# A change to a kernel

A Trainium2 kernel in raw Bass. Each change is traced through the code before it is run; then its result is given, and at the end why.

## The inputs

From the reference program:

~~~python
D_MODEL = 1024
BATCH = 1
SEQ = 512
DEPTH = 1
DEC_BATCH = 1
DEC_SEQ = 1024
PAST_LEN = 128
H_RET = 8
DK_RET = 64
DV_RET = 64
RET_CHUNK = 128
H_MLA = 4
MLA_Q_RANK = 256
MLA_KV_RANK = 128
MLA_NOPE = 128
MLA_ROPE = 64
MLA_V = 128
Q_BLOCK = 128
ROPE_BASE = 10000.0
D_MIX = H_RET * DV_RET + H_MLA * MLA_V
D_IN = 2 * H_RET * DK_RET + 2 * H_RET * DV_RET + MLA_Q_RANK + MLA_KV_RANK + MLA_ROPE
N_GROUPS = 4
EXPERTS_PER_GROUP = 8
N_EXPERTS = N_GROUPS * EXPERTS_PER_GROUP
TOP_K = 2
D_EXPERT = 512
MOE_BLOCK = 128
EPS = 1e-6
kernel_name = 'hymba_retnet_mla_hmoe_encoder'
_drawn_inputs = setup_inputs
def setup_inputs(seed: int = 0) -> dict:
    key = jax.random.key(seed)
    ks = jax.random.split(key, 20)
    f32 = jnp.float32
    nrm = lambda k, shape, scale: jax.random.normal(k, shape, f32) * scale
    base_decay = -(5.0 + jnp.arange(H_RET, dtype=f32)) * math.log(2.0)
    return {
        'x_prompt': nrm(ks[0], (BATCH, SEQ, D_MODEL), 1.0),
        'x_sample': nrm(ks[1], (DEC_BATCH, DEC_SEQ, D_MODEL), 1.0),
        'g_mix': 1.0 + nrm(ks[2], (DEPTH, D_MODEL), 0.01),
        'w_in': nrm(ks[3], (DEPTH, D_MODEL, D_IN), D_MODEL ** -0.5),
        'ret_log_decay': base_decay[None, None, :] + nrm(ks[4], (DEPTH, 2, H_RET), 0.1),
        'ret_gn_g': 1.0 + nrm(ks[5], (DEPTH, H_RET * DV_RET), 0.01),
        'mla_q_norm_g': 1.0 + nrm(ks[6], (DEPTH, MLA_Q_RANK), 0.01),
        'w_q_up': nrm(ks[7], (DEPTH, MLA_Q_RANK, H_MLA * (MLA_NOPE + MLA_ROPE)), MLA_Q_RANK ** -0.5),
        'mla_kv_norm_g': 1.0 + nrm(ks[8], (DEPTH, MLA_KV_RANK), 0.01),
        'w_kv_up': nrm(ks[9], (DEPTH, MLA_KV_RANK, H_MLA * (MLA_NOPE + MLA_V)), MLA_KV_RANK ** -0.5),
        'w_out': nrm(ks[10], (DEPTH, D_MIX, D_MODEL), D_MIX ** -0.5),
        'g_ffn': 1.0 + nrm(ks[11], (DEPTH, D_MODEL), 0.01),
        'w_router_group': nrm(ks[12], (DEPTH, D_MODEL, N_GROUPS), D_MODEL ** -0.5),
        'w_router_expert': nrm(ks[13], (DEPTH, D_MODEL, N_EXPERTS), D_MODEL ** -0.5),
        'w_exp_gate': nrm(ks[14], (DEPTH, N_EXPERTS, D_MODEL, D_EXPERT), D_MODEL ** -0.5),
        'w_exp_up': nrm(ks[15], (DEPTH, N_EXPERTS, D_MODEL, D_EXPERT), D_MODEL ** -0.5),
        'w_exp_down': nrm(ks[16], (DEPTH, N_EXPERTS, D_EXPERT, D_MODEL), D_EXPERT ** -0.5),
        'g_final': 1.0 + nrm(ks[17], (D_MODEL,), 0.01),
    }
def setup_inputs(seed=0):
    import zlib
    import numpy as np
    out = dict(_drawn_inputs(seed))
    spreads = {}
    factors = {'g_mix': 3.03,
     'ret_gn_g': 5.763,
     'mla_q_norm_g': 8.0,
     'mla_kv_norm_g': 7.256,
     'g_ffn': 3.097,
     'g_final': 5.744}
    for name, (base, spread) in spreads.items():
        noise = np.random.default_rng([zlib.crc32(name.encode()), seed]).standard_normal(out[name].shape)
        drawn = base * np.exp(spread * noise) if base else spread * noise
        out[name] = __import__('jax').numpy.asarray(drawn.astype(out[name].dtype))
    for name, factor in factors.items():
        out[name] = (out[name] * factor).astype(out[name].dtype)
    return out
~~~

## The kernel

This version passes the check below. Parts that the changes do not touch are left out, as marked.

~~~python
from contextlib import ExitStack
import numpy as np
import concourse.bass as bass
from concourse import mybir
F32 = mybir.dt.float32
F32R = mybir.dt.float32r
BF16 = mybir.dt.bfloat16
I32 = mybir.dt.int32
U32 = mybir.dt.uint32
ALU = mybir.AluOpType
ACT = mybir.ActivationFunctionType
AX = mybir.AxisListType
P = 128
D = 1024
KD = D // P
SEQS = ((0, 4), (4, 8))
TILES = 12
TOK = TILES * P
HR, DR = 8, 64
RW = HR * DR
HM, NOPE, ROPE, VD = 4, 128, 64, 128
QRANK, KVRANK = 256, 128
CW = QRANK + KVRANK + ROPE
# ... lines 24 to 27 left out
W_QN, W_KT, W_VT, W_QR, W_CAT = 0, 1024, 1536, 2048, 2560
class Steps:
    def __init__(self, eng, sem, per):
        self.eng, self.sem, self.per, self.base, self.n = eng, sem, per, 0, 0
# ... lines 32 to 44 left out
    for half in (0, 1):
        body(0, half, False)
    with eng.Fori(1, tiles // 2 - 1) as r:
        for half in (0, 1):
            body(r, half, False)
    for half in (0, 1):
        body(tiles // 2 - 1, half, half == 1)
def settle_waits(eng, tick):
    eng.sem_inc(tick, 1)
# ... lines 54 to 64 left out
def phase_sem(nc, sems, name):
    sems.append(nc.alloc_semaphore(name))
    return sems[-1]
def phase_project(nc, x_all, w_in, g_mix, g_q, g_kv, rope, ident_d, log_decay, gn_g, dist_d, index_d, span_d, mid, mixT, w_cat, absorb, shared):
    with ExitStack() as ctx:
        def sb(name, shape, dt=F32):
            return ctx.enter_context(nc.sbuf_tensor("a_" + name, shape, dt))
        sems = phase_sems(nc, ctx)
        def sem(name):
            return phase_sem(nc, sems, "a_" + name)
        N = TILES
        NST = 6
        HW = DR // 2
        w_hi = shared[:, 0:3 * KD * 512].rearrange("p (s k n) -> p s k n", s=3, k=KD)
        w_lo_rest = sb("w_lo", [P, 2, KD, 512], F32R)
        w_lo = [shared[:, 3 * KD * 512:4 * KD * 512].rearrange("p (k n) -> p k n", k=KD), w_lo_rest[:, 0], w_lo_rest[:, 1]]
        x_sb = sb("x_sb", [P, 2, D])
        xT_hi, xT_lo = sb("xT_hi", [P, 2, D], F32R), sb("xT_lo", [P, 2, D], F32R)
        late = sb("late", [P, NST, 512])
# ... lines 84 to 95 left out
        ident = sb("ident", [P, P])
        g_col, eps = sb("g_col", [P, KD]), sb("eps", [P, 1])
        index, rate, wk = sb("index", [P, 4]), sb("rate", [P, 2, HR]), sb("wk", [P, 2, HR])
        rate2, dec = sb("rate2", [P, HR]), sb("dec", [P, HR])
        ssq, root, rstd = sb("ssq", [P, N]), sb("root", [P, N]), sb("rstd", [P, N])
# ... lines 101 to 106 left out
        gate = [late[:, i] for i in range(2)]
# ... lines 108 to 110 left out
        junk = early[:, 0:512].bitcast(BF16)
# ... lines 112 to 125 left out
        s_const, s_tabs, s_eps, s_absorb = sem("const"), sem("tabs"), sem("eps"), sem("absorb")
        s_raw, s_raw2 = ([sem(f"{n}{i}") for i in range(NST)] for n in ("raw", "raw2_"))
        s_whi, s_wlo = sem("whi"), sem("wlo")
        s_x = [sem("x0"), sem("x1")]
        s_xt, s_hi, s_lo = sem("xt"), sem("hi"), sem("lo")
        s_sq, s_root, s_rstd = sem("sq"), sem("root"), sem("rstd")
        s_pv, s_vev, s_vm, s_vc = sem("pv"), sem("vev"), sem("vm"), sem("vc")
        s_pk, s_turn, s_krot, s_kw, s_kt, s_ktev = (sem(n) for n in ("pk", "turn", "krot", "kw", "kt", "ktev"))
        s_own, s_ownev, s_scan, s_zero = sem("own"), sem("ownev"), sem("scan"), sem("zero")
# ... lines 135 to 149 left out
        for first, tiles in SEQS:
# ... lines 151 to 243 left out
            def keep(t):
                pool.wait_ge(s_rtev, t + 1)
                pool.dma_start(mixT[t][:, 0:RW], retT).then_inc(s_rst, 16)
# ... lines 247 to 428 left out
            def square(t):
                act.wait_ge(s_x[t % 2], 16 * (t // 2 + 1))
                one = slice(t, t + 1)
                if t:
                    act.wait_ge(s_root, t)
                nc.scalar.activation(junk, x_sb[:, t % 2, :], ACT.Square, accum_out=ssq[:, one]).then_inc(s_sq, 1)
                act.wait_ge(s_sq, t + 1)
                nc.scalar.activation(root[:, one], ssq[:, one], ACT.Sqrt, bias=eps[:, 0:1],
                                     scale=1.0 / D).then_inc(s_root, 1)
# ... lines 438 to 796 left out
    first = table[k][c] * 512
    return shared[:, first:first + 512]
def phase_latent(nc, mid, w_cat, w_out, rope, ident_d, mixT, absorb, shared):
    SCALE = float(NOPE + ROPE) ** -0.5
    with ExitStack() as ctx:
        def sb(name, shape, dt=F32):
            return ctx.enter_context(nc.sbuf_tensor("c_" + name, shape, dt))
        sems = phase_sems(nc, ctx)
        def sem(name):
            return phase_sem(nc, sems, "c_" + name)
        ident = sb("ident", [P, P])
        angles = sb("angles", [P, TILES, 2, DR])
        work, late = sb("work", [P, 4096]), sb("late", [P, 3, 512])
        w_hi, w_lo = shared[:, 0:W_CAT], shared[:, W_CAT:2 * W_CAT]
# ... lines 811 to 836 left out
        s_whi, s_wlo, s_ohi, s_olo = sem("whi"), sem("wlo"), sem("ohi"), sem("olo")
# ... lines 838 to 873 left out
        def _(sp):
# ... lines 875 to 886 left out
            def keep_out(g):
                _, h, b = groups[g]
# ... lines 889 to 923 left out
        def _(pool):
            for t in range(TILES):
                pool.wait_ge(s_chi, t + 1)
                cols = slice(t * P, (t + 1) * P)
# ... lines 928 to 935 left out
        def _(pe):
# ... lines 937 to 950 left out
            def queries(g):
                _, h, b = groups[g]
# ... lines 953 to 958 left out
                cols = slice(b * 512, (b + 1) * 512)
# ... lines 960 to 964 left out
            def rotary(n):
# ... lines 966 to 975 left out
                for j in range(2):
                    for k in range(2):
                        cols = slice((2 * n + j) * P, (2 * n + j + 1) * P)
# ... lines 979 to 999 left out
            def fold(h, c):
# ... lines 1001 to 1007 left out
                rows = slice(W_VT + h * P, W_VT + (h + 1) * P)
                cols = slice(c * 512, (c + 1) * 512)
                three_passes(pe, pz[:], w_hi[:, rows], w_lo[:, rows], w_hi[:, cols], w_lo[:, cols],
                             True, True).then_inc(s_f, 1)
            def scores(u):
                s, h, b, j = units[u]
                g = u // 4
                first, tiles = SEQS[s]
# ... lines 1016 to 1041 left out
            def weigh(g, part):
                s, h, b = groups[g]
                first, tiles = SEQS[s]
# ... lines 1045 to 1112 left out
        def _(act):
            def split_tile(t):
                act.wait_ge(s_ct[t % 3], 16 * (t // 3 + 1))
                cols = slice(t * P, (t + 1) * P)
# ... lines 1117 to 1119 left out
            def take_m(c):
                act.wait_ge(s_m, c + 1)
                nc.scalar.activation(m_hi[:, c * 512:(c + 1) * 512], pt[:, c * 512:(c + 1) * 512], ACT.Copy,
                                     scale=SCALE).then_inc(s_mhi, 1)
# ... lines 1124 to 1162 left out
            def expo(u):
# ... lines 1164 to 1169 left out
                one = slice(u % 2, u % 2 + 1)
                nc.scalar.activation(p_sb[u % 2][:, 0:S], ps[u % 2][:, 0:S], ACT.Exp, bias=nmax[:, one],
                                     accum_out=total[:, one]).then_inc(s_exp, 1)
# ... lines 1173 to 1261 left out
        def _(dve):
            def take_m(c):
                cols = slice(c * 512, (c + 1) * 512)
# ... lines 1265 to 1318 left out
            def normalize(u):
                S = SEQS[units[u][0]][1] * P
                one = slice(u % 2, u % 2 + 1)
# ... lines 1322 to 1366 left out
            dve.wait_ge(s_whi, 1)
            nc.vector.tensor_tensor(w_lo[:, 0:W_VT], absorb[:], w_hi[:, 0:W_VT].bitcast(F32),
                                    ALU.subtract).then_inc(s_wlo, 1)
            dve.wait_ge(s_whi, 2)
            nc.vector.tensor_tensor(w_lo[:, W_VT:W_QR], w_raw[:, 0:512], w_hi[:, W_VT:W_QR].bitcast(F32),
                                    ALU.subtract)
            nc.vector.scalar_tensor_tensor(out=w_lo[:, W_QR:W_CAT], in0=w_raw[:, 512:1024], scalar=SCALE,
                                           in1=w_hi[:, W_QR:W_CAT].bitcast(F32), op0=ALU.mult,
                                           op1=ALU.subtract).then_inc(s_wlo, 1)
# ... lines 1376 to 1396 left out
NE, NG, EPG = 32, 4, 8
FE = 512
ROWS = TILES * P
MORE = 2 * ROWS // (P + 1)
# ... lines 1401 to 1403 left out
NOWHERE = 1 << 20
def raw_span(j):
    return slice(2048 * (j % 2), 2048 * (j % 2 + 1))
KB = 1024
SHARED_WORDS, SPLIT_WORDS, PLAIN_WORDS = 16384, 11264, 25536
class Map:
# ... lines 1410 to 1424 left out
    def add(self, shape, dt=F32):
# ... lines 1426 to 1431 left out
class Experts:
    def __init__(self, shared, split, plain, sem):
        halves = Map(split, 32 * KB)
        self.w_hi = [shared[:, m * 4096:(m + 1) * 4096] for m in range(3)]
        self.w_lo = [shared[:, 12288:16384], split[:, 0:4096], split[:, 4096:8192]]
        self.xT_hi, self.xT_lo = halves.add([P, D], F32R), halves.add([P, D], F32R)
        self.hT_hi, self.hT_lo = halves.add([P, FE], F32R), halves.add([P, FE], F32R)
        place = Map(plain, 84 * KB)
        self.raw = place.at([P, 3, 4096], F32, 0)
        self.y_sb = [place.at([P, D], F32, (48 + 4 * i) * KB) for i in range(2)]
        self.xg = [place.at([P, D], F32, (56 + 4 * i) * KB) for i in range(2)]
        self.act_g, self.h_sb = place.at([P, FE], F32, 80 * KB), place.at([P, FE], F32, 82 * KB)
        sb = place.add
        self.ident = sb([P, P])
        self.g_row, self.eps = sb([P, D]), sb([P, 1])
        self.lists = sb([P, NE, 2], I32)
# ... lines 1448 to 1454 stand in the diff
        self.s_raw = [sem(f"raw{j}") for j in range(6)]
        self.s_whi = [sem(f"whi{j}") for j in range(6)]
# ... lines 1457 to 1471 stand in the diff
    with ExitStack() as ctx:
        def sem(name):
            return phase_sem(nc, sems, "d_" + name)
        halves, place = Map(split, 0), Map(plain, ex.end)
        sb = place.add
        blocks, n_pairs, raw = ex.blocks, ex.n_pairs, ex.raw
        mT_hi, mT_lo = halves.at([P, 2, D], F32R, 0), halves.at([P, 2, D], F32R, 8 * KB)
        x2, h_sb = place.at([P, 2, D], F32, 48 * KB), place.at([P, 2, D], F32, 56 * KB)
        mx, xr = place.at([P, 2, D], F32, 64 * KB), place.at([P, 2, D], F32, 72 * KB)
        hT = place.at([P, D], F32, 80 * KB)
        empty = place.at([P, NE * ROWS // P * 2], I32, 56 * KB)
        upto = place.at([P, MORE + AHEAD, NE], F32, 64 * KB)
        uses = place.at([P, MORE + AHEAD, NE], F32, 68 * KB)
        ident, g_row = ex.ident, ex.g_row
# ... lines 1486 to 1491 stand in the diff
        ssq, root, rstd = sb([P, 1]), sb([P, 1]), sb([P, 1])
        g8, g8max, e8 = sb([P, 8]), sb([P, 8]), sb([P, 8])
        g8i, e8i = sb([P, 8], U32), sb([P, 8], U32)
        gf, ef = sb([P, 1]), sb([P, 2])
        mask, pen, lem = sb([P, NE]), sb([P, NE]), sb([P, NE])
        hot = sb([P, 3, NE])
        seen = sb([P, NE])
        prod = sb([P, NE])
# ... lines 1500 to 1505 left out
        many_i, many, incl = sb([P, NE], I32), sb([P, NE]), sb([P, NE])
# ... lines 1507 to 1513 left out
        s_mhi, s_mlo, s_po, s_x2, s_sq, s_root, s_rstd, s_h = (
            sem(n) for n in ("mhi", "mlo", "po", "x2", "sq", "root", "rstd", "h"))
        s_ht, s_htev, s_r, s_rev, s_hot, s_pp, s_spot = (sem(n) for n in ("ht", "htev", "r", "rev", "hot", "pp", "spot"))
# ... lines 1517 to 1521 left out
        def _(sp):
            sp.dma_start(mx[:, 0, :], mixT[0]).then_inc(s_in[0], 16)
            sp.dma_start(xr[:, 0, :], x_all[0]).then_inc(s_xr[0], 16)
            sp.dma_start(ident[:], ident_d).then_inc(s_const, 16)
            sp.dma_start(route[:], route_d).then_inc(s_const, 16)
            sp.dma_start(g_row[:], g_ffn.partition_broadcast(P)).then_inc(s_const, 16)
# ... lines 1528 to 1531 left out
            def tile(r, half, last):
# ... lines 1533 to 1543 left out
                if isinstance(r, int) and t in (1, TILES - 2):
                    for j in range(3) if t == 1 else range(3, 6):
                        sp.dma_start(raw[:, j // 2, raw_span(j)],
                                     w_exp[j // 2][0][:, raw_span(j)]).then_inc(ex.s_raw[j], 16)
            pairs(sp, TILES, tile)
        @block.gpsimd
        def _(pool):
            nc.gpsimd.memset(eps[:], EPS).then_inc(s_init, 1)
            spare = empty[:].rearrange("p (m n a) -> p m n a", n=P, a=2)
# ... lines 1553 to 1563 left out
            def tile(r, half, last):
                t = 2 * r + half
                pool.wait_ge(s_x2, t + 1)
                settle_waits(pool, s_tick)
                pool.dma_start(x_mid[t], x2[:, half, :]).then_inc(s_keep[half], 16)
                pool.wait_ge(s_h, t + 1)
                settle_waits(pool, s_tick)
                pool.dma_start(h_rows[t], h_sb[:, half, :]).then_inc(s_keep[half], 16)
                if not (isinstance(t, int) and t == 0):
                    enter(t - 1, 1 - half)
            def enter(t, half):
                pool.wait_ge(s_spot, t + 1)
                settle_waits(pool, s_tick)
                for c in range(2):
                    pool.indirect_dma_start(out=table, out_offset=bass.IndirectOffsetOnAxis(
                        ap=spot_i[:, half, c:c + 1], axis=0), in_=entry[:, half, c, :],
                        in_offset=None).then_inc(s_tab[half], 16)
            pairs(pool, TILES, tile)
            enter(TILES - 1, 1)
            for half in range(2):
                pool.wait_ge(s_keep[half], 16 * TILES)
                pool.wait_ge(s_tab[half], 16 * TILES + 16 * half)
        @block.tensor
        def _(pe):
            def project(t, half):
                pe.wait_ge(s_mlo, t + 1)
                pe.wait_ge(s_x2, t - 1 if not isinstance(t, int) else max(0, t - 1))
                for b in range(2):
                    for k in range(KD):
                        rows = slice(k * P, (k + 1) * P)
# ... lines 1594 to 1599 left out
            def place_in_queue(t):
                pe.wait_ge(s_hot, t + 1)
                pe.matmul(pp[:, 0:NE], before, hot[:, 2, :], start=True, stop=False)
                pe.matmul(pp[:, 0:NE], ones, seen[:], start=False, stop=True).then_inc(s_pp, 1)
# ... lines 1604 to 1629 left out
        def _(act):
            def split(t, r, half):
                act.wait_ge(s_in[half], 16 * (r + 1))
                act.wait_ge(s_po, t - 1 if not isinstance(t, int) else max(0, t - 1))
                nc.scalar.copy(mT_hi[:, half, :], mx[:, half, :]).then_inc(s_mhi, 1)
# ... lines 1635 to 1642 left out
            def tile(r, half, last):
# ... lines 1644 to 1650 left out
                nc.scalar.activation(root[:], ssq[:], ACT.Sqrt, bias=eps[:], scale=1.0 / D).then_inc(s_root, 1)
# ... lines 1652 to 1658 left out
            act.wait_ge(s_po, TILES)
# ... lines 1660 to 1662 left out
        def _(dve):
            def split(t, half):
                dve.wait_ge(s_mhi, t + 1)
                nc.vector.tensor_tensor(mT_lo[:, half, :], mx[:, half, :], mT_hi[:, half, :].bitcast(F32),
                                        ALU.subtract).then_inc(s_mlo, 1)
# ... lines 1668 to 1702 left out
            def tile(r, half, last):
# ... lines 1704 to 1708 left out
                nc.vector.tensor_tensor(x2[:, half, :], po[half], xr[:, half, :], ALU.add).then_inc(s_x2, 1)
                dve.wait_ge(s_root, t + 1)
                nc.vector.reciprocal(rstd[:], root[:]).then_inc(s_rstd, 1)
                dve.wait_ge(s_rstd, t + 1)
                nc.vector.scalar_tensor_tensor(out=h_sb[:, half, :], in0=x2[:, half, :], scalar=rstd[:, 0:1],
                                               in1=g_row[:], op0=ALU.mult, op1=ALU.mult).then_inc(s_h, 1)
# ... lines 1715 to 1720 left out
                settle_waits(dve, s_tock)
                steps.chain(nc.vector.max(g8max[:], g8[:]))
                settle_waits(dve, s_tock)
# ... lines 1724 to 1731 left out
                settle_waits(dve, s_tock)
                steps.chain(nc.vector.max(e8[:], lem[:]))
                settle_waits(dve, s_tock)
# ... lines 1735 to 1739 left out
                nc.vector.tensor_tensor(hot[:, 2, :], hot[:, 0, :], hot[:, 1, :], ALU.add).then_inc(s_hot, 1)
# ... lines 1741 to 1745 left out
            dve.wait_ge(s_spot, TILES)
# ... lines 1747 to 1749 left out
        def count_blocks(dve):
# ... lines 1751 to 1758 left out
                                               step_no[:].unsqueeze(2).broadcast_to(shape), ALU.is_le))
            nc.vector.tensor_reduce(who[:], upto[:], AX.X, ALU.add)
            tail.chain(nc.vector.tensor_tensor(uses[:], upto[:], many[:].unsqueeze(1).broadcast_to(shape), ALU.mult))
            nc.vector.tensor_reduce(gone[:], uses[:], AX.X, ALU.add)
            tail.chain(nc.vector.tensor_scalar(who[:], who[:], float(NE - 1), None, ALU.min))
            tail.chain(nc.vector.tensor_tensor(base[:], step_no[:], gone[:], ALU.subtract))
            tail.chain(nc.vector.tensor_scalar(base[:], base[:], 1.0, float(P), ALU.add, ALU.mult))
            nc.vector.tensor_copy(blocks[:, 0, NE:], who[0:1, :])
            nc.vector.tensor_scalar(blocks[:, 1, NE:], base[0:1, :], float(ROWS - P), None, ALU.min)
            tail.chain(nc.vector.tensor_scalar(many_i[:, 0:1], incl[:, NE - 1:NE], float(NE + 1), None, ALU.add))
            tail.chain(nc.vector.tensor_scalar(many_i[:, 0:1], many_i[:, 0:1], 1, None, ALU.logical_shift_right))
            nc.vector.tensor_copy(n_pairs[:, 0:1], many_i[0:1, 0:1])
            nc.vector.tensor_scalar(n_pairs[:, 1:2], many_i[0:1, 0:1], -1.0, None, ALU.add).then_inc(ex.s_pairs, 1)
        return s_h, count_blocks
def phase_experts(nc, block, sems, split, plain, acc, ex, w_exp, h_rows, table, s_tick, x_mid, g_final, out, s_normed, count_blocks):
    KF = FE // P
    with ExitStack() as ctx:
        def sem(name):
            return phase_sem(nc, sems, "e_" + name)
        ident, w_hi, w_lo, raw = ex.ident, ex.w_hi, ex.w_lo, ex.raw
        lists, late, code, xg, y_sb, gate = ex.lists, ex.late, ex.code, ex.xg, ex.y_sb, ex.gate
        xT_hi, xT_lo, act_g, h_sb = ex.xT_hi, ex.xT_lo, ex.act_g, ex.h_sb
        hT_hi, hT_lo, g_row, eps = ex.hT_hi, ex.hT_lo, ex.g_row, ex.eps
        ssq, root, rstd = ex.ssq, ex.root, ex.rstd
        blocks, n_pairs = ex.blocks, ex.n_pairs
        x_sum = [raw[:, t // 4, (t % 4) * D:(t % 4 + 1) * D] for t in range(TILES)]
        junk = act_g[:].bitcast(BF16)
        py, px = acc[:, 0:1024], acc[:, 2048:3072]
        pg, pu, ph = acc[:, 1024:1536], acc[:, 1536:2048], acc[:, 3072:3584]
        s_const = sem("const")
        s_raw, s_whi, s_wlo = ex.s_raw, ex.s_whi, ex.s_wlo
        s_xt, s_xhi, s_xlo = sem("xt"), sem("xhi"), sem("xlo")
        s_lists, s_copied, s_coded = sem("lists"), sem("copied"), sem("coded")
        s_late, s_xg, s_store = ([sem(f"{n}{i}") for i in range(2)] for n in ("late", "xg", "store"))
        s_gate, s_up, s_y = ex.s_gate, ex.s_up, ex.s_y
        s_silu, s_h, s_ht, s_hhi, s_hlo = (sem(n) for n in ("silu", "h", "ht", "hhi", "hlo"))
        s_ya, s_yd = sem("ya"), sem("yd")
# ... lines 1796 to 1811 stand in the diff
            sp.dma_start(g_row[:], g_final.partition_broadcast(P)).then_inc(s_const, 16)
            def load(n, e, pieces):
                for j in pieces:
                    sp.wait_ge(s_wlo[j], n)
                    sp.dma_start(raw[:, j // 2, span(j)], w_exp[j // 2][e][:, span(j)]).then_inc(s_raw[j], 16)
# ... lines 1817 to 1823 stand in the diff
                        load(n, n, range(4))
# ... lines 1825 to 1843 stand in the diff
            by_place = table.rearrange("(r x) a -> r (x a)", x=NE)
            def gather_rows(half, index):
                pool.indirect_dma_start(out=xg[half][:], out_offset=None, in_=h_rows,
                                        in_offset=bass.IndirectOffsetOnAxis(ap=index, axis=0),
                                        bounds_check=ROWS - 1, oob_is_err=False).then_inc(s_xg[half], 16)
            def add_rows(n, half, index):
                pool.wait_ge(s_ya, n + 1)
                pool.wait_ge(s_yd, n + 1)
                settle_waits(pool, s_tick)
                pool.indirect_dma_start(out=x_rows, out_offset=bass.IndirectOffsetOnAxis(ap=index, axis=0),
                                        in_=y_sb[half][:], in_offset=None, bounds_check=ROWS - 1,
                                        oob_is_err=False, compute_op=ALU.add).then_inc(s_store[half], 16)
            def list_late(half, n):
                row = pool.value_load(blocks[0:1, 1, bass.ds(n, 1)], min_val=0, max_val=ROWS - P)
                e = pool.value_load(blocks[0:1, 0, bass.ds(n, 1)], min_val=0, max_val=NE - 1)
                pool.dma_start(late[half][:], by_place[bass.ds(row, P), bass.ds(2 * e, 2)]).then_inc(s_late[half], 16)
            pool.dma_start(lists.rearrange("p e a -> p (e a)"), by_place[0:P, :]).then_inc(s_lists, 16)
            pool.wait_ge(s_lists, 16)
# ... lines 1862 to 1899 stand in the diff
                    pool.wait_ge(s_xt, 2 * n + 2)
# ... lines 1901 to 1909 stand in the diff
                for j in range(4):
                    k = 4 * b + j
                    ins = pe.transpose(px[:, k * P:(k + 1) * P], xg[half][:, k:D:KD], ident[:])
                ins.then_inc(s_xt, 1)
            def take_in(m, acc, n):
                for k in range(KD):
                    if k % 4 == 0:
                        pe.wait_ge(s_wlo[2 * m + k // 4], n + 1)
                    rows, cols = slice(k * P, (k + 1) * P), slice(k * FE, (k + 1) * FE)
# ... lines 1919 to 1929 stand in the diff
                    for b in range(2):
                        rows, cols = slice(k * P, (k + 1) * P), slice(k * D + b * 512, k * D + (b + 1) * 512)
                        ins = three_passes(pe, py[:, b * 512:(b + 1) * 512], hT_hi[:, rows], hT_lo[:, rows],
                                           w_hi[2][:, cols], w_lo[2][:, cols], k == 0, k == KF - 1)
                return ins
            def turn_hidden(n):
                pe.wait_ge(s_h, n + 1)
                pe.wait_ge(s_hlo, n)
                for k in range(KF):
                    ins = pe.transpose(ph[:, k * P:(k + 1) * P], h_sb[:, k:FE:KF], ident[:])
                ins.then_inc(s_ht, 1)
# ... lines 1941 to 1968 stand in the diff
                    nc.scalar.copy(xT_hi[:, b * 512:(b + 1) * 512], px[:, b * 512:(b + 1) * 512]).then_inc(s_xhi, 1)
            def take_y(n, r, half):
                act.wait_ge(s_y, n + 1)
                act.wait_ge(s_copied, n + 1)
# ... lines 1973 to 1986 stand in the diff
                    split(0, n)
                rows_hi(n)
                if again:
                    split(1, n)
                    split(2, n)
                    split(3, n)
                if isinstance(r, int):
                    if n:
                        late(0, True)
                else:
                    take_y(n - 2, r - 1, half)
# ... lines 1998 to 2021 stand in the diff
                    dve.wait_ge(s_xhi, 2 * n + b + 1)
                    nc.vector.tensor_tensor(xT_lo[:, cols], px[:, cols], xT_hi[:, cols].bitcast(F32),
                                            ALU.subtract).then_inc(s_xlo, 1)
            def take_y(n, r, half):
                dve.wait_ge(s_y, n + 1)
                dve.wait_ge(s_copied, n + 1)
                dve.wait_ge(s_store[half], 16 * r)
                nc.vector.tensor_scalar(y_sb[half][:, 512:1024], py[:, 512:1024], gate[half][:, 0:1], None,
                                        ALU.mult).then_inc(s_yd, 1)
            nc.vector.memset(eps[:], EPS).then_inc(s_eps, 1)
            def hidden(n):
# ... lines 2033 to 2044 stand in the diff
                    split(0, n)
                    hidden(n - 1)
                rows_lo(n)
                if again:
                    split(1, n)
                    split(2, n)
                    split(3, n)
                else:
                    count_blocks(dve)
                if isinstance(r, int):
                    if n:
                        late(0)
# ... lines 2057 to 2076 stand in the diff
    ang = pos[:, None] * inv[None, :]
    cos, sin = np.cos(ang), np.sin(ang)
    rope = np.stack([np.concatenate([cos, cos], 1), np.concatenate([-sin, sin], 1)], 1)
    j, i = np.arange(P)[:, None], np.arange(P)[None, :]
    n = np.arange(P)
    return {
        "rope": rope.reshape(TILES, P, 2, DR).astype(np.float32),
        "ident": np.eye(P, dtype=np.float32),
        "dist": np.stack([np.maximum(i - j, 0), np.maximum(j - i, 0)], 1).astype(np.float32),
# ... lines 2086 to 2103 left out
def build(nc, d, out):
# ... lines 2105 to 2111 left out
    with ExitStack() as ctx:
        s_tick, s_tock = (ctx.enter_context(nc.semaphore(n)) for n in ("tick", "tock"))
        shared = ctx.enter_context(nc.sbuf_tensor("shared", [P, SHARED_WORDS], F32R))
        with nc.sbuf_tensor("absorb", [P, W_VT], F32) as absorb:
# ... lines 2116 to 2118 left out
        w_exp = [d[n].rearrange("e (p k) n -> e p (k n)", p=P) for n in ("w_gate", "w_up", "w_down")]
        sems = phase_sems(nc, ctx)
        split = ctx.enter_context(nc.sbuf_tensor("split", [P, SPLIT_WORDS], F32R))
        plain = ctx.enter_context(nc.sbuf_tensor("plain", [P, PLAIN_WORDS], F32))
        ex = Experts(shared, split, plain, lambda name: phase_sem(nc, sems, "e_" + name))
        acc = ctx.enter_context(nc.psum_tensor("acc", [P, 4096], F32))
        block = ctx.enter_context(nc.Block())
        s_normed, count_blocks = phase_mix(
            nc, block, sems, shared, split, plain, acc, ex, mixT, d["x"], d["g_ffn"], d["w_rg"], d["w_re"], d["ident"],
            d["route"], d["blocks"], x_mid, h_rows.rearrange("(t p) n -> t p n", p=P), table, s_tick, s_tock, w_exp)
        phase_experts(nc, block, sems, split, plain, acc, ex, w_exp, h_rows, table, s_tick, x_mid, d["g_final"], out,
# ... lines 2130 to 2147 left out
~~~

## The check

Each version is built for the chip and then run in the instruction-level simulator with its race detector on. The run must end, and the outputs must be finite and agree with the reference within bounds. A version can fail by a data race, a semaphore race, a deadlock, NaN or inf, wrong values, a read of memory that it has not written, or a refusal by the build. The simulator fills memory that was never written with NaN and refuses most reads of bytes that still belong to an earlier tile.

## Change 1, to the kernel above

~~~diff
--- before.py
+++ after.py
@@ -1448,7 +1448,8 @@
         self.late = [sb([P, 2], I32) for _ in range(2)]
         self.code = [sb([P, 1], I32) for _ in range(2)]
         self.gate = [sb([P, 1]) for _ in range(2)]
-        self.ssq, self.root, self.rstd = sb([P, TILES]), sb([P, TILES]), sb([P, TILES])
+        self.ssq, self.root, self.rstd = (sb([P, TILES + 3]) for _ in range(3))
+        self.spare = sb([P, 1], I32)
         self.blocks = sb([1, 2, NBLK], I32)
         self.n_pairs = sb([1, 2], I32)
         self.end = place.next
@@ -1457,15 +1458,17 @@
         self.s_wlo = [sem(f"wlo{j}") for j in range(6)]
         self.s_gate, self.s_up, self.s_y = sem("gate"), sem("up"), sem("y")
         self.s_pairs = sem("pairs")
-    def upper(self, eng, j, n):
+    def source(self, j, moved):
+        return self.raw[:, 0 if moved else j // 2, raw_span(j)]
+    def upper(self, eng, j, n, moved=False):
         eng.wait_ge(self.s_raw[j], 16 * (n + 1))
         eng.wait_ge((self.s_gate, self.s_up, self.s_y)[j // 2], n)
         cols = raw_span(j)
-        eng.copy(self.w_hi[j // 2][:, cols], self.raw[:, j // 2, cols]).then_inc(self.s_whi[j], 1)
-    def lower(self, eng, j, n):
+        eng.copy(self.w_hi[j // 2][:, cols], self.source(j, moved)).then_inc(self.s_whi[j], 1)
+    def lower(self, eng, j, n, moved=False):
         eng.wait_ge(self.s_whi[j], n + 1)
         cols = raw_span(j)
-        eng.tensor_tensor(self.w_lo[j // 2][:, cols], self.raw[:, j // 2, cols],
+        eng.tensor_tensor(self.w_lo[j // 2][:, cols], self.source(j, moved),
                           self.w_hi[j // 2][:, cols].bitcast(F32), ALU.subtract).then_inc(self.s_wlo[j], 1)
 def phase_mix(nc, block, sems, shared, split, plain, acc, ex, mixT, x_all, g_ffn, w_rg, w_re, ident_d, route_d, blocks_d, x_mid,
               h_rows, table, s_tick, s_tock, w_exp):
@@ -1486,6 +1489,7 @@
         route = sb([P, 2 * NE + 2 * P])
         e_id, e_grp = route[:, 0:NE], route[:, NE:2 * NE]
         before, ones = route[:, 2 * NE:2 * NE + P], route[:, 2 * NE + P:]
+        ex.ones = ones
         w_r, g_col = sb([P, KD, NG + NE]), sb([P, KD])
         eps = sb([P, 1])
         junk = sb([P, D], BF16)
@@ -1796,16 +1800,26 @@
         s_eps = sem("eps")
         s_xmid = [sem(f"xmid{j}") for j in range(6)]
         s_sq, s_root, s_rstd, s_out, s_kept = (sem(n) for n in ("sq", "root", "rstd", "out", "kept"))
+        s_diag, s_across, s_both, s_twice, s_index = (sem(n) for n in ("diag", "across", "both", "twice", "index"))
+        s_za, s_zb, s_late_out = sem("za"), sem("zb"), sem("late_out")
+        py_end, p_twice, p_across = acc[:, 1024:2048], px, acc[:, 3584:3584 + P]
+        diag, both = h_sb[:, 0:P], h_sb[:, P:2 * P]
+        id_a, id_b, hits = (h_sb[:, 2 * P + i:2 * P + i + 1] for i in range(3))
+        order = list(range(4, TILES)) + list(range(4))
         span = raw_span
-        def pair_count(eng):
-            return eng.value_load(n_pairs[0:1, 0:1], min_val=NE // 2, max_val=(NE + MORE + 1) // 2)
+        def last_pair(eng):
+            return eng.value_load(n_pairs[0:1, 1:2], min_val=NE // 2 - 1, max_val=(NE + MORE + 1) // 2 - 1)
         def each_block(eng, body):
             for half in range(2):
-                body(0, half)
+                body(0, half, False)
             eng.wait_ge(ex.s_pairs, 1)
-            with eng.Fori(1, pair_count(eng)) as r:
+            last = last_pair(eng)
+            with eng.Fori(1, last) as r:
                 for half in range(2):
-                    body(r, half)
+                    body(r, half, False)
+            for half in range(2):
+                body(last, half, True)
+            return last
         @block.sync
         def _(sp):
             sp.wait_ge(s_normed, TILES)
@@ -1817,7 +1831,7 @@
             def expert(n):
                 return n if isinstance(n, int) else sp.value_load(blocks[0:1, 0, bass.ds(n, 1)], min_val=0,
                                                                   max_val=NE - 1)
-            def step(r, half):
+            def step(r, half, final):
                 n = 2 * r + half
                 if isinstance(r, int):
                     if n:
@@ -1825,19 +1839,34 @@
                 else:
                     load(n, expert(n), range(4))
                     load(n - 1, expert(n - 1), (4, 5))
-            each_block(sp, step)
-            last = sp.value_load(n_pairs[0:1, 1:2], min_val=0, max_val=(NE + MORE + 1) // 2)
-            load(2 * last + 1, expert(2 * last + 1), (4, 5))
-            pairs_done = pair_count(sp)
+            last = each_block(sp, step)
+            e_end = expert(2 * last + 1)
+            for j in (4, 5):
+                sp.wait_ge(s_wlo[j - 4], 2 * last + 2)
+                sp.dma_start(ex.source(j, True), w_exp[2][e_end][:, span(j)]).then_inc(s_raw[j], 16)
             for half in range(2):
-                sp.wait_ge(s_store[half], 16 * pairs_done)
-            for j in range(6):
+                sp.wait_ge(s_store[half], 16 * last)
+            def fetch(j):
                 sp.dma_start(raw[:, j // 2, span(j)].rearrange("p (t n) -> p t n", t=2),
                              x_mid[2 * j:2 * j + 2].rearrange("t p n -> p t n")).then_inc(s_xmid[j], 16)
-            for t in range(TILES):
-                sp.wait_ge(s_out, t + 1)
-                sp.dma_start(out[t], x_sum[t]).then_inc(s_kept, 16)
+            def keep(i):
+                sp.wait_ge(s_out, i + 1)
+                sp.dma_start(out[order[i]], x_sum[order[i]]).then_inc(s_kept, 16)
+            for j in (2, 3):
+                sp.wait_ge(s_wlo[j], 2 * last + 2)
+                fetch(j)
+            for j in (4, 5):
+                sp.wait_ge(s_wlo[j], 2 * last + 1)
+                fetch(j)
+            for i in range(3):
+                keep(i)
+            for j in (0, 1):
+                sp.wait_ge(s_wlo[4 + j], 2 * last + 2)
+                fetch(j)
+            for i in range(3, TILES):
+                keep(i)
             sp.wait_ge(s_kept, 16 * TILES)
+            sp.wait_ge(s_late_out, 32)
         @block.gpsimd
         def _(pool):
             x_rows = x_mid.rearrange("t p n -> (t p) n")
@@ -1862,38 +1891,38 @@
             settle_waits(pool, s_tick)
             for half in range(2):
                 gather_rows(half, lists[:, half, 0:1])
-            for n in range(NE - 2):
+            for n in range(NE - 4):
                 half = n % 2
                 if n >= 2:
                     pool.wait_ge(s_ya, n - 1)
                     pool.wait_ge(s_yd, n - 1)
                 nc.gpsimd.tensor_copy(gate[half], lists[:, n, 1:2].bitcast(F32)).then_inc(s_copied, 1)
+                if n + 2 >= NE - 4:
+                    nc.gpsimd.tensor_copy(late[half], lists[:, n + 2, :]).then_inc(s_coded, 1)
                 pool.wait_ge(s_xt, 2 * n + 2)
                 settle_waits(pool, s_tick)
-                if n + 2 < NE - 2:
-                    gather_rows(half, lists[:, n + 2, 0:1])
-                else:
-                    pool.wait_ge(ex.s_pairs, 1)
-                    list_late(half, n + 2)
-                    pool.wait_ge(s_late[half], 16)
-                    settle_waits(pool, s_tick)
-                    gather_rows(half, late[half][:, 0:1])
+                gather_rows(half, lists[:, n + 2, 0:1])
                 if n >= 2:
                     pool.wait_ge(s_store[half], 16 * (n // 2))
                 if n:
                     add_rows(n - 1, 1 - half, lists[:, n - 1, 0:1])
-            nc.gpsimd.tensor_copy(code[1], lists[:, NE - 3, 0:1]).then_inc(s_coded, 1)
-            pool.wait_ge(s_coded, 1)
-            with pool.Fori(NE // 2 - 1, pair_count(pool)) as r:
+            nc.gpsimd.tensor_copy(code[1], lists[:, NE - 5, 0:1]).then_inc(s_coded, 1)
+            pool.wait_ge(s_coded, 3)
+            pool.wait_ge(ex.s_pairs, 1)
+            def take_list(r, half):
+                n = 2 * r + half
+                pool.wait_ge(s_store[half], 16 * r)
+                pool.wait_ge(s_ya, n - 1)
+                pool.wait_ge(s_yd, n - 1)
+                settle_waits(pool, s_tick)
+                nc.gpsimd.tensor_copy(code[half], late[half][:, 0:1])
+                nc.gpsimd.tensor_copy(gate[half], late[half][:, 1:2].bitcast(F32)).then_inc(s_copied, 1)
+                pool.wait_ge(s_copied, n + 1)
+            last = last_pair(pool)
+            with pool.Fori(NE // 2 - 2, last) as r:
                 for half in range(2):
                     n = 2 * r + half
-                    pool.wait_ge(s_store[half], 16 * r)
-                    pool.wait_ge(s_ya, n - 1)
-                    pool.wait_ge(s_yd, n - 1)
-                    settle_waits(pool, s_tick)
-                    nc.gpsimd.tensor_copy(code[half], late[half][:, 0:1])
-                    nc.gpsimd.tensor_copy(gate[half], late[half][:, 1:2].bitcast(F32)).then_inc(s_copied, 1)
-                    pool.wait_ge(s_copied, n + 1)
+                    take_list(r, half)
                     pool.wait_ge(s_xg[half], 16 * (r + 1))
                     list_late(half, n + 2)
                     pool.wait_ge(s_late[half], 16 * (r - NE // 2 + 3))
@@ -1901,9 +1930,28 @@
                     settle_waits(pool, s_tick)
                     gather_rows(half, late[half][:, 0:1])
                     add_rows(n - 1, 1 - half, code[1 - half])
-            last = pool.value_load(n_pairs[0:1, 1:2], min_val=0, max_val=(NE + MORE + 1) // 2)
-            pool.wait_ge(s_store[0], 16 * last + 16)
-            add_rows(2 * last + 1, 1, code[1])
+            take_list(last, 0)
+            add_rows(2 * last - 1, 1, code[1])
+            take_list(last, 1)
+            pool.wait_ge(s_xt, 4 * last + 4)
+            settle_waits(pool, s_tick)
+            for half in range(2):
+                pool.indirect_dma_start(out=xg[half][:], out_offset=None, in_=x_rows,
+                                        in_offset=bass.IndirectOffsetOnAxis(ap=code[half], axis=0),
+                                        bounds_check=ROWS - 1, oob_is_err=False).then_inc(s_xg[half], 16)
+            pool.wait_ge(s_xg[0], 16 * (last + 2))
+            pool.wait_ge(s_ya, 2 * last + 1)
+            pool.wait_ge(s_yd, 2 * last + 1)
+            nc.gpsimd.tensor_tensor(xg[0][:], xg[0][:], y_sb[0][:], ALU.add).then_inc(s_za, 1)
+            out_rows = out.rearrange("t p n -> (t p) n")
+            pool.wait_ge(s_kept, 16 * TILES)
+            pool.wait_ge(s_index, 3)
+            for half in range(2):
+                pool.wait_ge(s_out, TILES + half + 1)
+                settle_waits(pool, s_tick)
+                pool.indirect_dma_start(out=out_rows, out_offset=bass.IndirectOffsetOnAxis(
+                    ap=code[1] if half else ex.spare[:], axis=0), in_=xg[half][:], in_offset=None,
+                    bounds_check=ROWS - 1, oob_is_err=False).then_inc(s_late_out, 16)
         @block.tensor
         def _(pe):
             def transpose_rows(b, half):
@@ -1919,11 +1967,12 @@
                     ins = three_passes(pe, acc[:], xT_hi[:, rows], xT_lo[:, rows], w_hi[m][:, cols],
                                        w_lo[m][:, cols], k == 0, k == KD - 1)
                 return ins
-            def give_out(n, ks):
+            def give_out(n, ks, py=py, own=False):
                 if 0 in ks:
                     pe.wait_ge(s_hlo, n + 1)
-                    pe.wait_ge(s_ya, n)
-                    pe.wait_ge(s_yd, n)
+                    if not own:
+                        pe.wait_ge(s_ya, n)
+                        pe.wait_ge(s_yd, n)
                 for k in ks:
                     if k % 2 == 0:
                         pe.wait_ge(s_wlo[4 + k // 2], n + 1)
@@ -1941,28 +1990,37 @@
             pe.wait_ge(s_xg[0], 16)
             transpose_rows(0, 0)
             transpose_rows(1, 0)
-            def step(r, half):
+            def step(r, half, final):
                 n = 2 * r + half
                 pe.wait_ge(s_xlo, 2 * (n + 1))
                 pe.wait_ge(s_h, n)
                 take_in(0, pg, n).then_inc(s_gate, 1)
                 take_in(1, pu, n).then_inc(s_up, 1)
-                pe.wait_ge(s_xg[1 - half], 16 * (r + half + 1))
-                transpose_rows(0, 1 - half)
-                transpose_rows(1, 1 - half)
+                if not (final and half):
+                    pe.wait_ge(s_xg[1 - half], 16 * (r + half + 1))
+                    transpose_rows(0, 1 - half)
+                    transpose_rows(1, 1 - half)
                 if isinstance(r, int) and n == 0:
                     turn_hidden(0)
                 else:
                     give_out(n - 1, (0, 1, 2))
                     turn_hidden(n)
                     give_out(n - 1, (3,)).then_inc(s_y, 1)
-            each_block(pe, step)
-            last = pe.value_load(n_pairs[0:1, 1:2], min_val=0, max_val=(NE + MORE + 1) // 2)
-            give_out(2 * last + 1, range(KF)).then_inc(s_y, 1)
+            last = each_block(pe, step)
+            pe.wait_ge(s_diag, 1)
+            pe.matmul(p_across, ex.ones, diag, start=True, stop=True).then_inc(s_across, 1)
+            give_out(2 * last + 1, range(KF), py_end, True).then_inc(s_y, 1)
+            pe.wait_ge(s_both, 1)
+            pe.wait_ge(s_ya, 2 * last + 1)
+            pe.wait_ge(s_yd, 2 * last + 1)
+            for b in range(2):
+                cols = slice(b * 512, (b + 1) * 512)
+                ins = pe.matmul(p_twice[:, cols], both, y_sb[0][:, cols], start=True, stop=True)
+            ins.then_inc(s_twice, 1)
         @block.scalar
         def _(act):
-            def split(j, n):
-                ex.upper(nc.scalar, j, n)
+            def split(j, n, moved=False):
+                ex.upper(nc.scalar, j, n, moved)
             def rows_hi(n):
                 for b in range(2):
                     act.wait_ge(s_xt, 2 * n + b + 1)
@@ -1973,14 +2031,14 @@
                 act.wait_ge(s_store[half], 16 * r)
                 nc.scalar.activation(y_sb[half][:, 0:512], py[:, 0:512], ACT.Copy,
                                      scale=gate[half][:, 0:1]).then_inc(s_ya, 1)
-            def late(n, first):
-                split(4, n)
-                split(5, n)
+            def late(n, first, moved=False):
+                split(4, n, moved)
+                split(5, n, moved)
                 act.wait_ge(s_ht, n + 1)
                 if not first:
                     act.wait_ge(s_y, n)
                 nc.scalar.copy(hT_hi[:], ph[:]).then_inc(s_hhi, 1)
-            def step(r, half):
+            def step(r, half, final):
                 n = 2 * r + half
                 again = not (isinstance(r, int) and n == 0)
                 if again:
@@ -1998,24 +2056,29 @@
                     late(n - 1, False)
                 act.wait_ge(s_gate, n + 1)
                 nc.scalar.activation(act_g[:], pg[:], ACT.Silu).then_inc(s_silu, 1)
-            each_block(act, step)
-            last = act.value_load(n_pairs[0:1, 1:2], min_val=0, max_val=(NE + MORE + 1) // 2)
+            last = each_block(act, step)
+            act.wait_ge(s_eps, 1)
+            nc.scalar.activation(root[:, TILES + 2:], eps[:], ACT.Sqrt, bias=eps[:])
             take_y(2 * last, last, 0)
-            late(2 * last + 1, False)
-            take_y(2 * last + 1, last, 1)
-            act.wait_ge(s_eps, 1)
-            for t in range(TILES):
-                act.wait_ge(s_xmid[t // 2], 16)
-                act.wait_ge(s_rstd, t)
-                one = slice(t, t + 1)
-                nc.scalar.activation(junk, x_sum[t], ACT.Square, accum_out=ssq[:, one]).then_inc(s_sq, 1)
-                act.wait_ge(s_sq, t + 1)
+            late(2 * last + 1, False, True)
+            def square(i, rows):
+                one = slice(i, i + 1)
+                nc.scalar.activation(junk, rows, ACT.Square, accum_out=ssq[:, one]).then_inc(s_sq, 1)
+                act.wait_ge(s_sq, i + 1)
                 nc.scalar.activation(root[:, one], ssq[:, one], ACT.Sqrt, bias=eps[:],
                                      scale=1.0 / D).then_inc(s_root, 1)
+            act.wait_ge(s_h, 2 * last + 2)
+            for i, t in enumerate(order):
+                act.wait_ge(s_xmid[t // 2], 16)
+                square(i, x_sum[t])
+            act.wait_ge(s_za, 1)
+            square(TILES, xg[0][:])
+            act.wait_ge(s_zb, 2)
+            square(TILES + 1, xg[1][:])
         @block.vector
         def _(dve):
-            def split(j, n):
-                ex.lower(nc.vector, j, n)
+            def split(j, n, moved=False):
+                ex.lower(nc.vector, j, n, moved)
             def rows_lo(n):
                 for b in range(2):
                     cols = slice(b * 512, (b + 1) * 512)
@@ -2033,12 +2096,12 @@
                 dve.wait_ge(s_silu, n + 1)
                 dve.wait_ge(s_up, n + 1)
                 nc.vector.tensor_tensor(h_sb[:], act_g[:], pu[:], ALU.mult).then_inc(s_h, 1)
-            def late(n):
+            def late(n, moved=False):
                 dve.wait_ge(s_hhi, n + 1)
                 nc.vector.tensor_tensor(hT_lo[:], ph[:], hT_hi[:].bitcast(F32), ALU.subtract).then_inc(s_hlo, 1)
-                split(4, n)
-                split(5, n)
-            def step(r, half):
+                split(4, n, moved)
+                split(5, n, moved)
+            def step(r, half, final):
                 n = 2 * r + half
                 again = not (isinstance(r, int) and n == 0)
                 if again:
@@ -2057,20 +2120,43 @@
                 else:
                     take_y(n - 2, r - 1, half)
                     late(n - 1)
-            each_block(dve, step)
-            last = dve.value_load(n_pairs[0:1, 1:2], min_val=0, max_val=(NE + MORE + 1) // 2)
+            last = each_block(dve, step)
             hidden(2 * last + 1)
             take_y(2 * last, last, 0)
-            late(2 * last + 1)
-            take_y(2 * last + 1, last, 1)
+            dve.wait_ge(s_copied, 2 * last + 2)
+            dve.wait_ge(s_ht, 2 * last + 2)
+            nc.vector.tensor_copy(id_a, code[0])
+            nc.vector.tensor_copy(id_b, code[1]).then_inc(s_index, 1)
+            dve.wait_ge(s_index, 1)
+            nc.vector.tensor_scalar(diag, ident[:], id_b, None, ALU.mult).then_inc(s_diag, 1)
+            late(2 * last + 1, True)
+            dve.wait_ge(s_across, 1)
+            nc.vector.tensor_scalar(both, p_across, id_a, None, ALU.is_equal).then_inc(s_both, 1)
+            dve.wait_ge(s_both, 1)
+            nc.vector.tensor_reduce(hits, both, AX.X, ALU.add).then_inc(s_index, 1)
+            dve.wait_ge(s_index, 2)
+            nc.vector.scalar_tensor_tensor(out=ex.spare[:], in0=hits, scalar=float(NOWHERE), in1=id_a, op0=ALU.mult,
+                                           op1=ALU.add).then_inc(s_index, 1)
             dve.wait_ge(s_const, 16)
-            for t in range(TILES):
-                one = slice(t, t + 1)
-                dve.wait_ge(s_root, t + 1)
+            def scale(i, rows):
+                one = slice(i, i + 1)
+                dve.wait_ge(s_root, i + 1)
                 nc.vector.reciprocal(rstd[:, one], root[:, one]).then_inc(s_rstd, 1)
-                dve.wait_ge(s_rstd, t + 1)
-                nc.vector.scalar_tensor_tensor(out=x_sum[t], in0=x_sum[t], scalar=rstd[:, one], in1=g_row[:],
+                dve.wait_ge(s_rstd, i + 1)
+                nc.vector.scalar_tensor_tensor(out=rows, in0=rows, scalar=rstd[:, one], in1=g_row[:],
                                                op0=ALU.mult, op1=ALU.mult).then_inc(s_out, 1)
+            for i, t in enumerate(order):
+                if i == TILES - 2:
+                    dve.wait_ge(s_twice, 1)
+                    dve.wait_ge(s_xg[1], 16 * (last + 2))
+                    nc.vector.tensor_tensor(xg[1][:], xg[1][:], p_twice, ALU.add).then_inc(s_zb, 1)
+                    dve.wait_ge(s_zb, 1)
+                    dve.wait_ge(s_y, 2 * last + 2)
+                    nc.vector.scalar_tensor_tensor(out=xg[1][:], in0=py_end, scalar=gate[1][:, 0:1], in1=xg[1][:],
+                                                   op0=ALU.mult, op1=ALU.add).then_inc(s_zb, 1)
+                scale(i, x_sum[t])
+            for half in range(2):
+                scale(TILES + half, xg[half][:])
 def tables():
     inv = np.float32(1) / (10000.0 ** (np.arange(0, DR, 2) / DR)).astype(np.float32)
     pos = np.concatenate([np.arange(n * P, dtype=np.float32) for _, n in SEQS])
~~~

### Trace

1. Hunks in order.
 - `Experts`: `ssq/root/rstd` grow to 15 columns; new `spare`; `source(j, moved)` sends pieces 4 and 5 to `raw[:, 0, raw_span(j)]`.
 - `phase_mix`: `ex.ones` exported.
 - Names: new semaphores; `py_end` (acc 1024:2048, banks 2-3), `p_twice` (banks 4-5), `p_across` (bank 7); `diag/both/id_a/id_b/hits` inside `h_sb`.
 - `each_block`: last pair peeled off.
 - sync: moved load for the last block, reordered `x_mid` fetches and stores.
 - Pool: 28 static blocks; no add for the last two blocks; gathers from `x_rows`; scatter to `out`.
 - PE, ACT, DVE: tail matmuls, moved splits, two extra normalizations.

2. Peeling. `n_pairs[1]` is pairs-1, so `last`=pairs-1, and `Fori(1, last)` plus `body(last, ·)` covers r=0..last. Take last=20: blocks 0..41. PE transposes block 0, then n+1 in steps 0..40, and the `final and half` guard drops block 42, so `s_xt` ends at 84. The Pool wait `4*last+4`=84 is met.

3. Pool lists. For n=26 and 27, `late[half]` takes `lists[:, 28]` and `lists[:, 29]`, raising `s_coded` to 2; `code[1]` takes list 27, making 3. The loop starts at r=14. Its first `list_late(half, 30)` makes `s_late` 16, and `16*(14-16+3)`=16; at r=15 it is 32. `add_rows(27, 1, code[1])` at r=14, half 0, uses the right indices. Was a wait lost with the removed else-branch? `ex.s_pairs` is waited before `last_pair(pool)`, ahead of every `list_late`.

4. Stores. Half 0 adds blocks 0,2..38 and half 1 adds 1,3..39: 20 each, so `s_store` reaches 320 on both, equal to `16*last`. Could the gather from `x_rows` read before the add of 39 lands? `take_list(last, 1)` waits `s_store[1]` at 320, and `take_list(last, 0)` waited `s_store[0]` at 320. `xg` itself is free at `s_xt` 84, and its semaphore then reaches 16·22=352, the awaited `16*(last+2)`.

5. `h_sb` reuse. `id_a` is written after DVE waits `s_ht` at 42, so `turn_hidden(41)` has read `h_sb`. `code` is read after `s_copied` 42, incremented by the Pool copy that follows the `code` copy; each Q7 core takes its own share in order. `diag` waits `s_index` 1; `hits` waits `s_both`; `spare` waits `s_index` 2.

6. PSUM. `py_end` covers `pg` and `pu`. Their last readers are Silu(41) and `hidden(41)`; PE waited `s_h` 42 in `turn_hidden(41)`, and `hidden` waits `s_silu`. `p_twice` covers `px`, last read by `rows_lo(41)`; PE waited `s_xlo` at 84. `p_across` sits in bank 7, apart from `ph` in bank 6. DVE instructions have one PSUM tensor input each, as the Trainium skill's PSUM page asks. Operand shapes: [P,128] ones, [P,128] diag; `both` against 512-column halves of `y_sb[0]`.

7. Values. `p_across[p,q]` is `id_b[q]`; `both[p,q]` marks equal rows; `p_twice[q]` is block 40's contribution to block 41's row. `hits*NOWHERE` pushes duplicates out of bounds in the half-0 scatter, so the row goes out once, with both contributions. Unused lanes give finite leftovers and are dropped. The scatter waits `s_kept` at 192, so plain stores to `out` come first.

8. Fetches over `raw`. j=2,3 wait `s_wlo` 42; j=4,5 wait `s_wlo[4/5]` 41, the last use of `raw[:, 2]`; j=0,1 wait `s_wlo[4/5]` 42, the last use of the moved bytes. Does `keep(2)` block `fetch(0)` forever? `order` begins with tiles 4..11, which need only j=2..5, so no cycle appears.

9. The moved load's bytes: `raw[:, 0, 0:2048]` is piece 0, and `sp.wait_ge(s_wlo[j - 4], 2 * last + 2)` means piece 0 of block 41 was read. The memory is free.

10. The moved load's semaphore. It still does `.then_inc(s_raw[j], 16)`. In `load`, `sp.wait_ge(s_wlo[j], n)` ensured the previous load of the same j had landed and been consumed before another shared `s_raw[j]`. The removed `load(2 * last + 1, ..., (4, 5))` carried `s_wlo[4]` at 41. The replacement has only `s_wlo[0]` at 42. Does that imply that load 40 of piece 4 landed?
 - sync, step 41: `load(41, range(4))`, then `load(40, (4, 5))`, whose wait is `s_wlo[4]` at 40. That load raises `s_raw[4]` from 640 to 656.
 - DVE, step 40 ends with `late(39)`, which supplies that 40. DVE's step 41 opens with `split(0, 41)`, making `s_wlo[0]` 42, then `hidden(40)`, `rows_lo`, `split(1..3)`, and only at its end `late(40)`, which uses piece 4 of block 40.
 - ACT's `split(0, 41)` waits `s_raw[0]` and `s_gate` 41; neither depends on piece 4 of block 40.
 So `s_wlo[0]`=42 can come while the piece-4 load of block 40, 128×8 KiB = 1 MiB, is in flight, and the moved load is issued beside it.

11. Consequence. ACT's `late(40)` waits `s_raw[4]` at `16*(40+1)`=656. Starting at 640, the old load and the moved load both add 16; either can satisfy the wait. Does the shared sync queue order them? The Trainium skill's DMA page says that completion is not FIFO per issuing engine, and that two DMAs in flight sharing one semaphore can let a wait pass before the earlier one has landed. Nothing between them is a wait on the first. ACT could then read `raw[:, 2, 0:2048]` partly old.

12. Piece 5: `s_wlo[1]` at 42 comes from `split(1, 41)`, also before `late(40)` in DVE order. `hidden(40)` in front of it needs `s_up` 41, again independent of piece 5. The same gap, with a longer interval.

13. Space: `Experts` grows by 32 bytes; the whole of `plain` depends on omitted lines, so its total cannot be formed.

14. Weighing: the arithmetic, banks, stores and final scatter close. The open fault is in step 10: two unordered DMA increments on `s_raw[4]` (and `s_raw[5]`) with a wait between their values. A resulting overlap on `raw[:, 2]` would be a consequence, so a semaphore race is the expected first report. Doubt remains over whether the detector treats same-queue DMAs as ordered.

Verdict before the run: it fails with a semaphore race (chance of passing: 32 in 100).

### Result

The version failed with a semaphore race.

~~~text
SemaphoreRace: Activation (I-11356) waits for semaphore $106 e_raw4 >= 496, which can be met by SP (I-9765) (incremented it to 496) and also by SP (I-9788) (incremented it to 512): on hardware the wait may pass after either.
~~~

## Why change 1 failed

Another version passed the same check. Against the failing version:

~~~diff
--- before.py
+++ after.py
@@ -1457,11 +1457,14 @@
         self.s_whi = [sem(f"whi{j}") for j in range(6)]
         self.s_wlo = [sem(f"wlo{j}") for j in range(6)]
         self.s_gate, self.s_up, self.s_y = sem("gate"), sem("up"), sem("y")
-        self.s_pairs = sem("pairs")
+        self.s_pairs, self.s_moved = sem("pairs"), [sem("moved0"), sem("moved1")]
     def source(self, j, moved):
         return self.raw[:, 0 if moved else j // 2, raw_span(j)]
     def upper(self, eng, j, n, moved=False):
-        eng.wait_ge(self.s_raw[j], 16 * (n + 1))
+        if moved:
+            eng.wait_ge(self.s_moved[j - 4], 16)
+        else:
+            eng.wait_ge(self.s_raw[j], 16 * (n + 1))
         eng.wait_ge((self.s_gate, self.s_up, self.s_y)[j // 2], n)
         cols = raw_span(j)
         eng.copy(self.w_hi[j // 2][:, cols], self.source(j, moved)).then_inc(self.s_whi[j], 1)
@@ -1772,7 +1775,7 @@
             tail.chain(nc.vector.tensor_scalar(many_i[:, 0:1], incl[:, NE - 1:NE], float(NE + 1), None, ALU.add))
             tail.chain(nc.vector.tensor_scalar(many_i[:, 0:1], many_i[:, 0:1], 1, None, ALU.logical_shift_right))
             nc.vector.tensor_copy(n_pairs[:, 0:1], many_i[0:1, 0:1])
-            nc.vector.tensor_scalar(n_pairs[:, 1:2], many_i[0:1, 0:1], -1.0, None, ALU.add).then_inc(ex.s_pairs, 1)
+            nc.vector.tensor_scalar(n_pairs[:, 1:2], many_i[0:1, 0:1], float(-NE // 2), None, ALU.add).then_inc(ex.s_pairs, 1)
         return s_h, count_blocks
 def phase_experts(nc, block, sems, split, plain, acc, ex, w_exp, h_rows, table, s_tick, x_mid, g_final, out, s_normed, count_blocks):
     KF = FE // P
@@ -1808,7 +1811,7 @@
         order = list(range(4, TILES)) + list(range(4))
         span = raw_span
         def last_pair(eng):
-            return eng.value_load(n_pairs[0:1, 1:2], min_val=NE // 2 - 1, max_val=(NE + MORE + 1) // 2 - 1)
+            return eng.value_load(n_pairs[0:1, 1:2], min_val=0, max_val=(MORE + 1) // 2) + (NE // 2 - 1)
         def each_block(eng, body):
             for half in range(2):
                 body(0, half, False)
@@ -1843,7 +1846,7 @@
             e_end = expert(2 * last + 1)
             for j in (4, 5):
                 sp.wait_ge(s_wlo[j - 4], 2 * last + 2)
-                sp.dma_start(ex.source(j, True), w_exp[2][e_end][:, span(j)]).then_inc(s_raw[j], 16)
+                sp.dma_start(ex.source(j, True), w_exp[2][e_end][:, span(j)]).then_inc(ex.s_moved[j - 4], 16)
             for half in range(2):
                 sp.wait_ge(s_store[half], 16 * last)
             def fetch(j):
~~~

The moved load of the last block's down weights still ends in `.then_inc(s_raw[j], 16)`, but its guard is now `sp.wait_ge(s_wlo[j - 4], 2 * last + 2)`. That guard watches pieces 0 and 1, not piece j.

The message's 496 is `16 * (n + 1)` for n = 30. Every load of piece 4 made by `load` waits until that piece of the block before it has been read, so only the moved load can meet this wait as well. It brings the count to `16 * (2 * last + 2)`, which is 512, so here `last` is 15. I-9765 is `load(n - 1, expert(n - 1), (4, 5))` for block 30, taking 480 to 496. I-9788 is the moved load for block 31, taking it to 512. DVE's `split(0, n)` for n = 31 satisfies the moved load's guard before its `late(n - 1)` touches piece 4 of block 30. So both DMAs can be in flight while Activation waits for 496.

The rule comes from the message and from the Trainium skill's DMA page: two in-flight DMAs sharing a semaphore can fill each other's count. In the passing kernel, `load(2 * last + 1, expert(2 * last + 1), (4, 5))` waited `s_wlo[j]` at 31, after that wait and its reads.

The repair gives the moved load `ex.s_moved[j - 4]` and the moved `upper` its own wait for 16. This cures the fault: nothing else raises either count. The other changed lines store the number of pairs less 16 and add 15 back, so `last` keeps its value.

A chip could be harmed. The skill page reports stale partitions read this way, so `upper` could copy old weights; not run.

The trace in hindsight. The forecast was right. Step 10 decided it: the shared `s_raw[j]` with a guard on `s_wlo[0]` only; step 11 drew the consequence. Its example used `last` = 20, giving 640 to 656; the run had 15, giving 480, 496 and 512, the same arithmetic. Step 14's doubt about whether the checker orders two DMAs of one queue is settled for this wait: it does not accept them as ordered. Step 12's twin on piece 5 is not named by the message; the passing version lacks it too, since `s_moved` has one semaphore per piece. Step 13 leaned on left-out lines for the total and said so.

To carry over. When a DMA's destination moves and its guard is swapped for one that frees the new bytes, check whether the old guard also kept two increments of the same completion semaphore apart. If it did, and a wait still asks for a count between the two increments, the new guard or another wait must keep them apart too, or the DMA needs its own semaphore.
